# A change to a kernel

A Trainium2 kernel in Tile. Each change is traced through the code before it is run; then its result is given, and at the end why.

## The inputs

From the reference program:

~~~python
D_MODEL = 2048
BATCH = 1
SEQ = 256
DEPTH = 2
GRID_W = 64
HEAD_DIM = 128
N_MIX_HEADS = 12
N_KV_HEADS = 4
N_MEM_HEADS = 4
N_MEM = 256
NA_WIN_H = 8
NA_WIN_W = 16
Q_BLOCK = 128
D_FF = 4 * D_MODEL
ROPE_THETA = 10000.0
EPS = 1e-6
N_MIXERS = 2
N_A_LAYERS = (DEPTH + 1) // N_MIXERS
N_B_LAYERS = DEPTH // N_MIXERS
MIX_WIDTH = N_MIX_HEADS * HEAD_DIM
KV_WIDTH = N_KV_HEADS * HEAD_DIM
MEM_WIDTH = N_MEM_HEADS * HEAD_DIM
A_IN_WIDTH = 3 * MIX_WIDTH + MEM_WIDTH
B_IN_WIDTH = MIX_WIDTH + 2 * KV_WIDTH + MEM_WIDTH
CAT_WIDTH = MIX_WIDTH + MEM_WIDTH
kernel_name = "hybrid_natten_axialgqa_encoder"
_drawn_inputs = setup_inputs
def setup_inputs(seed: int = 0) -> dict:
    key = jax.random.key(seed)
    ks = jax.random.split(key, 16)
    f32 = jnp.float32
    def dense(k, shape, fan_in):
        return jax.random.normal(k, shape, f32) * (fan_in ** -0.5)
    def gain(k, shape):
        return 1.0 + 0.02 * jax.random.normal(k, shape, f32)
    return {
        "x": jax.random.normal(ks[0], (BATCH, SEQ, D_MODEL), f32),
        "mem": jax.random.normal(ks[1], (BATCH, N_MEM, D_MODEL), f32),
        "mem_norm": gain(ks[2], (D_MODEL,)),
        "attn_norm": gain(ks[3], (DEPTH, D_MODEL)),
        "mlp_norm": gain(ks[4], (DEPTH, D_MODEL)),
        "a_w_in": dense(ks[5], (N_A_LAYERS, D_MODEL, A_IN_WIDTH), D_MODEL),
        "a_rpb": 0.1 * jax.random.normal(ks[6], (N_A_LAYERS, N_MIX_HEADS, 2 * NA_WIN_H - 1, 2 * NA_WIN_W - 1), f32),
        "b_w_in": dense(ks[7], (N_B_LAYERS, D_MODEL, B_IN_WIDTH), D_MODEL),
        "b_q_norm": gain(ks[8], (N_B_LAYERS, HEAD_DIM)),
        "b_k_norm": gain(ks[9], (N_B_LAYERS, HEAD_DIM)),
        "w_mem_kv": dense(ks[10], (DEPTH, D_MODEL, 2 * MEM_WIDTH), D_MODEL),
        "w_o": dense(ks[11], (DEPTH, CAT_WIDTH, D_MODEL), CAT_WIDTH),
        "w_up": dense(ks[12], (DEPTH, D_MODEL, D_FF), D_MODEL),
        "w_down": dense(ks[13], (DEPTH, D_FF, D_MODEL), D_FF),
        "final_norm": gain(ks[14], (D_MODEL,)),
    }
def setup_inputs(seed=0):
    import zlib
    import numpy as np
    out = dict(_drawn_inputs(seed))
    spreads = {}
    factors = {'mem_norm': 8.0,
     'attn_norm': 7.34,
     'a_rpb': 3.061,
     'b_q_norm': 8.0,
     'b_k_norm': 8.0,
     'final_norm': 2.789}
    for name, (base, spread) in spreads.items():
        noise = np.random.default_rng([zlib.crc32(name.encode()), seed]).standard_normal(out[name].shape)
        drawn = base * np.exp(spread * noise) if base else spread * noise
        out[name] = __import__('jax').numpy.asarray(drawn.astype(out[name].dtype))
    for name, factor in factors.items():
        out[name] = (out[name] * factor).astype(out[name].dtype)
    return out
~~~

## The kernel

This version passes the check below. Lines that stand in the diff are not repeated here, as marked.

~~~python
import math
from contextlib import ExitStack
import numpy as np
import concourse.bass as bass
import concourse.tile as tile
from concourse import mybir
from concourse._compat import with_exitstack
F32 = mybir.dt.float32
F32R = mybir.dt.float32r
AF = mybir.ActivationFunctionType
ALU = mybir.AluOpType
AX = mybir.AxisListType
P = 128
D = 2048
SEQ = 256
NT = SEQ // P
KT = D // P
DFF = 8192
HD = 128
NH = 12
NKV = 4
NMH = 4
GRID_W = 64
WIN_H, WIN_W = 8, 16
ROWS = SEQ // GRID_W
THETA = 10000.0
EPS = 1e-6
SCALE = HD**-0.5
CH = 2048
HALF = CH // 2
# ... lines 31 to 42 stand in the diff
    def __init__(self, kind, src, acts, first, last, start, done):
        self.kind, self.src, self.acts = kind, src, acts
        self.first, self.last, self.start, self.done = first, last, start, done
@with_exitstack
def encoder_kernel(ctx: ExitStack, tc: tile.TileContext, t: dict, out: bass.AP):
    nc = tc.nc
    const = ctx.enter_context(tc.tile_pool(name="const", bufs=1))
    wpool = ctx.enter_context(tc.tile_pool(name="wpool", bufs=1))
# ... lines 51 to 76 stand in the diff
    pending: list = []
    LOOK = 3
    def prep_to(n):
        while state["prep"] < min(n, 2 * len(plan)):
            i = state["prep"]
# ... lines 82 to 94 stand in the diff
        pending.append((state["tick"] + n, fn, args))
    def tick():
        state["tick"] += 1
        while True:
            due = [x for x in pending if x[0] <= state["tick"]]
            if not due:
# ... lines 101 to 139 stand in the diff
        plan.append(Work("S", src, acts, 0, True, start, done))
    def add_m(srcs, acts, done):
        box = {}
        for c, src in enumerate(srcs):
            def start(w, c=c):
                if c == 0:
                    box["ps"] = [ps_acc.tile([P, 512], F32, tag="acc", name="ps_m") for _ in range(NT)]
                w.ps = box["ps"]
            plan.append(Work("M", src, acts, c * 4, c == len(srcs) - 1, start, done))
    def split(dst_hi, dst_lo, src):
        nc.scalar.activation(dst_hi, src, AF.Copy)
        nc.vector.tensor_tensor(dst_lo, src, dst_hi.bitcast(F32), op=ALU.subtract)
    def rstd_of(ss, n, name):
        w = ss.shape[-1]
        v = small.tile([P, w], F32, tag="rs_v", name=f"{name}_v")
        nc.vector.tensor_scalar(v, ss, 1.0 / n, EPS, op0=ALU.mult, op1=ALU.add)
        r = small.tile([P, w], F32, tag="rs_r", name=f"{name}_r")
        nc.gpsimd.tensor_tensor(r, v, mhalf[:, :w], op=ALU.pow)
        return r
    def transposed(dst, srcs, ks, which):
        for a in range(0, len(ks), 2):
            pt = ps_att.tile([P, 2, SEQ], F32, tag="att", name="pt_n")
            for b, k in enumerate(ks[a : a + 2]):
# ... lines 163 to 184 stand in the diff
        s = work.tile([P, SEQ], F32, tag="sum_s", name=f"{name}_s")
        nc.vector.tensor_tensor(s, ps[:, :SEQ], a, op=ALU.add)
        return s
    def attend(qT, kT, v, head, cat, bias=None, gap=1):
# ... lines 189 to 195 stand in the diff
        if bias is not None:
            over = bass.AP(tensor=bias.tensor, offset=bias.offset,
                           ap=[bias.ap[0], [2 * GRID_W, NT], [1, SEQ]])
            nc.vector.scalar_tensor_tensor(sc, sc_ps, SCALE, over, op0=ALU.mult, op1=ALU.add)
            nc.vector.tensor_reduce(nm, sc, axis=AX.X, op=ALU.max, negate=True)
            src, scale = sc, 1.0
        else:
            mx = small.tile([P, NT], F32, tag="mx", name="mx")
            nc.vector.tensor_reduce(mx, sc_ps, axis=AX.X, op=ALU.max)
            nc.vector.tensor_scalar(nm, mx, -SCALE, None, op0=ALU.mult)
            src, scale = sc_ps, SCALE
        for s in range(NT):
            nc.scalar.activation(sc[:, s, :], src[:, s, :], AF.Exp, bias=nm[:, s : s + 1], scale=scale,
                                 accum_out=sm[:, s : s + 1])
        rs = small.tile([P, NT], F32, tag="rs", name="rs")
        nc.vector.reciprocal(rs, sm)
        for s in range(NT):
            nc.vector.tensor_scalar(sc[:, s, :], sc[:, s, :], rs[:, s : s + 1], None, op0=ALU.mult)
        later(gap, attend2, sc, v, head, cat, gap)
    def attend2(sc, v, head, cat, gap):
        pt = ps_att.tile([P, NT, SEQ], F32, tag="att", name="pt_a")
        for s in range(NT):
# ... lines 218 to 294 stand in the diff
        for hd in range(g * GH, (g + 1) * GH):
            add_s(t["w_aq"][hd], get("nT"), a_q_done(hd))
# ... lines 297 to 304 stand in the diff
        s = small.tile([P, NT], F32, tag="ss0", name="ss_t")
        nc.vector.tensor_reduce(s, ssq[which], axis=AX.X, op=ALU.add)
        return s
    def o_done(layer, nb):
        def f(w):
            which = 2 * layer
            for i in range(NT):
                hs = h[:, i, nb * 512 : (nb + 1) * 512]
                nc.vector.tensor_tensor(hs, w.ps[i], hs, op=ALU.add)
                sum_squares(which, i, nb)
            if nb == 0:
                box["hT"] = big.tile([P, KT, 512], F32R, tag="big", name=f"hT{layer}")
            later(1, transposed, box["hT"], [h[:, i, :] for i in range(NT)],
                  list(range(nb * 4, nb * 4 + 4)), (G_M0, G_M1)[layer])
            if nb == 3:
                def inv():
                    v = small.tile([P, NT], F32, tag="rs_v", name="mlp_v")
                    nc.vector.tensor_scalar(v, total(which), 1.0 / D, EPS, op0=ALU.mult, op1=ALU.add)
                    box["inv"] = keep.tile([P, NT], F32, tag="inv", name="inv")
                    nc.vector.reciprocal(box["inv"], v)
                later(2, inv)
        return f
    def up_done(layer, part, m):
        def f(w):
            if m == 0 and part == 0:
                box["h1"] = big.tile([P, KT, 512], F32R, tag="big", name=f"h1_{layer}")
            h1 = box["h1"]
            s = summed(w.ps, "up")
# ... lines 333 to 339 stand in the diff
                hs = h[:, i, nb * 512 : (nb + 1) * 512]
                nc.vector.scalar_tensor_tensor(hs, w.ps[i], box["inv"][:, i : i + 1], hs,
                                               op0=ALU.mult, op1=ALU.add)
# ... lines 343 to 359 stand in the diff
        for part in range(PARTS):
            for m in range(KT):
# ... lines 362 to 383 stand in the diff
            for b in range(2):
# ... lines 385 to 393 stand in the diff
            nc.scalar.activation(y.rearrange("p a b -> p (a b)"), w.ps[i], AF.Copy, scale=box["rstd"][:, i : i + 1])
            y2 = work.tile([P, 4, HD], F32, tag="b_y2", name="b_y2")
            nc.scalar.activation(y2, y, AF.Square)
            ss = small.tile([P, 4], F32, tag="b_ss", name="b_ss")
            nc.vector.tensor_reduce(ss, y2, axis=AX.X, op=ALU.add)
            r = rstd_of(ss, HD, "b_r")
            nc.vector.tensor_tensor(y, y, r[:, :, None].to_broadcast([P, 4, HD]), op=ALU.mult)
            o = work.tile([P, 4, HD], F32, tag="b_o", bufs=3, name="b_o")
            nc.vector.tensor_tensor(o, y, cg[:, i, None, :].to_broadcast([P, 4, HD]), op=ALU.mult)
            yv = y.rearrange("p h (a b c) -> p h a b c", a=2, b=2)
            y2v = y2.rearrange("p h (a b c) -> p h a b c", a=2, b=2)
            sv = sg[:, i, :].rearrange("p (a b c) -> p a b c", a=2, b=2)
            for a in range(2):
                for b in range(2):
                    nc.vector.tensor_tensor(y2v[:, :, a, b, :], yv[:, :, a, 1 - b, :],
                                            sv[:, None, a, b, :].to_broadcast([P, 4, 32]), op=ALU.mult)
            nc.vector.tensor_tensor(o, o, y2, op=ALU.add)
# ... lines 411 to 436 stand in the diff
        for i in range(NT):
# ... lines 438 to 467 stand in the diff
def m_chunks(w):
# ... lines 469 to 474 stand in the diff
    nh = rpb.shape[0]
    cols = np.arange(GRID_W)
    c0 = np.clip(cols - WIN_W // 2, 0, GRID_W - WIN_W)
    inside = (cols[None, :] >= c0[:, None]) & (cols[None, :] < c0[:, None] + WIN_W)
    dc = np.clip(cols[None, :] - cols[:, None] + WIN_W - 1, 0, 2 * WIN_W - 2)
    res = np.full((nh, 2, GRID_W, BJ, GRID_W), MASKED, np.float32)
    for r in range(2):
        for j in range(BJ):
            dr = j + ROWS + 1 - r
            res[:, r, :, j, :] = np.where(inside[None], rpb[:, dr][:, dc], np.float32(MASKED))
    return res.reshape(nh, P, BJ * GRID_W)
def rope_angles():
    tok = np.arange(SEQ)
    half = HD // 2
    inv = np.power(np.float32(THETA), -np.arange(0, half, 2, dtype=np.float32) / np.float32(half)).astype(np.float32)
    row = (tok // GRID_W).astype(np.float32)[:, None] * inv
    col = (tok % GRID_W).astype(np.float32)[:, None] * inv
    ang = np.concatenate([row, row, col, col], axis=1)
    sign = np.repeat(np.array([-1, 1, -1, 1], np.float32), half // 2)
    return np.cos(ang).astype(np.float32), (np.sin(ang) * sign).astype(np.float32)
def kernel(**inputs):
    import concourse.bacc as _bacc
    from concourse.bass_utils import run_bass_kernel_spmd as _run
    a = {k: np.asarray(v) for k, v in inputs.items()}
    a_in, b_in = a["a_w_in"][0], a["b_w_in"][0]
    mix, memw = NH * HD, NMH * HD
    cos, sin = rope_angles()
    def by_tile(x):
# ... lines 503 to 516 stand in the diff
        "w_aq": s_chunks(a_in[:, :mix]),
        "w_ak": s_chunks(a_in[:, mix : 2 * mix]),
        "w_av": m_chunks(a_in[:, 2 * mix : 3 * mix]),
        "w_aqm": s_chunks(a_in[:, 3 * mix :]),
        "w_b": m_chunks(b_in),
    }
    for i in range(2):
        arrays[f"w_km{i}"] = s_chunks(a["w_mem_kv"][i][:, :memw])
        arrays[f"w_vm{i}"] = m_chunks(a["w_mem_kv"][i][:, memw:])
        arrays[f"w_o{i}"] = m_chunks(a["w_o"][i])
        arrays[f"w_up{i}"] = s_chunks(a["w_up"][i])
        arrays[f"w_down{i}"] = m_chunks(a["w_down"][i])
    nc = _bacc.Bacc("TRN2", target_bir_lowering=False, num_devices=1)
    t = {
        n: nc.dram_tensor(f"in_{n}", v.shape, mybir.dt.from_np(v.dtype), kind="ExternalInput").ap()
        for n, v in arrays.items()
    }
    out = nc.dram_tensor("out_0", (SEQ, D), F32, kind="ExternalOutput").ap()
    with tile.TileContext(nc) as tc:
        encoder_kernel(tc, t, out)
    r = _run(nc, [{f"in_{n}": v for n, v in arrays.items()}], core_ids=[0])
    return r.results[0]["out_0"].reshape(1, SEQ, D)
~~~

## The check

Each version is built for the chip and then run in the instruction-level simulator with its race detector on. The run must end, and the outputs must be finite and agree with the reference within bounds. A version can fail by a data race, a semaphore race, a deadlock, NaN or inf, wrong values, a read of memory that it has not written, or a refusal by the build. The simulator fills memory that was never written with NaN and refuses most reads of bytes that still belong to an earlier tile. Tile gives a tile its slot at its first write; tiles of one tag take their slots in the order in which the code first writes them, while other ready work may be reordered; a deadlock over slots is found when the kernel is built. The race detector takes semaphore waits and drains, with what follows from them, as order. Queue order serves between TensorE's matmuls and transposes, except in the row-tile case below; on another engine it does not order a compute instruction's write after an earlier compute instruction's read, whatever the distance. It also counts as data races, when nothing orders them, two engines on one PSUM bank and 32-partition quadrant, reads included; two matmuls from different row tiles of one tiling mode into one bank and quadrant; and two Pool instructions in which different Q7 cores both read or both write the same 16 partitions, the cores being counted from each operand's start partition. A wait on an engine's compute instruction covers its earlier compute instructions. Most reads of SBUF or PSUM bytes last written under another tensor's name are refused, padding included.

## Change 1, to the kernel above

~~~diff
--- before.py
+++ after.py
@@ -31,12 +31,12 @@
 PARTS = 4
 MASKED = -1e30
 C_ID = 0
-C_G = C_ID + P
-C_COS = C_G + 5 * KT
+C_COS = C_ID + P
 C_SIN = C_COS + NT * HD
 C_QN = C_SIN + NT * HD
 C_KN = C_QN + HD
 C_END = C_KN + HD
+XW = KT * SEQ
 G_MEM, G_A0, G_A1, G_M0, G_M1 = range(5)
 BJ = ROWS + 2
 class Work:
@@ -51,26 +51,23 @@
     big = ctx.enter_context(tc.tile_pool(name="big", bufs=2))
     keep = ctx.enter_context(tc.tile_pool(name="keep", bufs=1))
     work = ctx.enter_context(tc.tile_pool(name="work", bufs=2))
-    small = ctx.enter_context(tc.tile_pool(name="small", bufs=4))
+    small = ctx.enter_context(tc.tile_pool(name="small", bufs=3))
     ps_acc = ctx.enter_context(tc.tile_pool(name="ps_acc", bufs=4, space=bass.MemoryType.PSUM))
     ps_att = ctx.enter_context(tc.tile_pool(name="ps_att", bufs=4, space=bass.MemoryType.PSUM))
-    mem_raw = []
-    for i in range(NT):
-        m = wpool.tile([P, CH], F32, tag="raw", bufs=3, name=f"mem{i}")
-        nc.sync.dma_start(m, t["mem"][i * P : (i + 1) * P, :])
-        mem_raw.append(m)
+    gains = const.tile([P, 5 * KT], F32, name="gains")
+    nc.scalar.dma_start(gains, t["gains"])
+    h = keep.tile([P, NT, D], F32, name="h")
+    mem0 = h.rearrange("p a b -> p (a b)")
+    for j in range(8):
+        nc.scalar.dma_start(mem0[:, j * 512 : (j + 1) * 512], t["memT"][:, j * 512 : (j + 1) * 512])
     cst = const.tile([P, C_END], F32, name="cst")
-    nc.scalar.dma_start(cst, t["cst"])
-    h = keep.tile([P, NT, D], F32, name="h")
-    for i in range(NT):
-        nc.scalar.dma_start(h[:, i, :], t["x"][i * P : (i + 1) * P, :])
     ident = cst[:, C_ID : C_ID + P]
+    ones = work.tile([P, P], F32, tag="pT", name="ones")
+    nc.gpsimd.memset(ones, 1.0)
     mhalf = const.tile([P, 8], F32, name="mhalf")
-    nc.vector.memset(mhalf, -0.5)
-    sq = const.tile([P, 512], F32, name="sq")
+    nc.gpsimd.memset(mhalf, -0.5)
     def gain(which, k):
-        c = C_G + which * KT + k
-        return cst[:, c : c + 1]
+        return gains[:, which * KT + k : which * KT + k + 1]
     plan: list[Work] = []
     halves = []
     state = {"prep": 0, "tick": 0}
@@ -82,13 +79,18 @@
             c, hf = divmod(i, 2)
             if hf == 0:
                 raw = wpool.tile([P, CH], F32, tag="raw", bufs=3, name=f"raw{c}")
-                nc.sync.dma_start(raw, plan[c].src)
+                step = 512 if c == 0 else CH
+                for a in range(0, CH, step):
+                    nc.sync.dma_start(raw[:, a : a + step], plan[c].src[:, a : a + step])
                 state["raw"] = raw
             r = state["raw"][:, hf * HALF : (hf + 1) * HALF]
             hi = wpool.tile([P, HALF], F32R, tag="hi", bufs=4, name=f"hi{i}")
-            nc.scalar.activation(hi, r, AF.Copy)
             lo = wpool.tile([P, HALF], F32R, tag="lo", bufs=4, name=f"lo{i}")
-            nc.vector.tensor_tensor(lo, r, hi.bitcast(F32), op=ALU.subtract)
+            step = 512 if c == 0 else HALF
+            for a in range(0, HALF, step):
+                nc.scalar.activation(hi[:, a : a + step], r[:, a : a + step], AF.Copy)
+                nc.vector.tensor_tensor(lo[:, a : a + step], r[:, a : a + step],
+                                        hi[:, a : a + step].bitcast(F32), op=ALU.subtract)
             halves.append((hi, lo))
             state["prep"] += 1
     def later(n, fn, *args):
@@ -101,39 +103,50 @@
                 return
             pending.remove(due[0])
             due[0][1](*due[0][2])
+    def m_products(w, hf, i, hi, lo):
+        acts = w.acts()
+        for j in range(2):
+            k = w.first + hf * 2 + j
+            s = slice(j * 512, (j + 1) * 512)
+            ah = acts[:, k, i * P : (i + 1) * P]
+            al = acts[:, k, SEQ + i * P : SEQ + (i + 1) * P]
+            nc.tensor.matmul(w.ps[i], ah, hi[:, s], start=k == 0, stop=False)
+            nc.tensor.matmul(w.ps[i], ah, lo[:, s], start=False, stop=False)
+            nc.tensor.matmul(w.ps[i], al, hi[:, s], start=False, stop=k == KT - 1)
+    def s_products(w, hf, hi, lo):
+        acts, ps = w.acts(), w.ps
+        for j in range(KT // 2):
+            k = hf * (KT // 2) + j
+            s = slice(j * P, (j + 1) * P)
+            nc.tensor.matmul(ps, hi[:, s], acts[:, k, :], start=k == 0, stop=False)
+            nc.tensor.matmul(ps[:, SEQ:], lo[:, s], acts[:, k, :SEQ], start=False, stop=k == KT - 1)
     def run_plan():
         n = 0
-        for c, w in enumerate(plan):
+        for w in plan[:-2]:
             if w.start is not None:
                 w.start(w)
-            acts = w.acts()
             for hf in range(2):
                 prep_to(n + LOOK)
                 hi, lo = halves[n]
                 halves[n] = None
                 if w.kind == "S":
-                    ps = w.ps
-                    for j in range(KT // 2):
-                        k = hf * (KT // 2) + j
-                        s = slice(j * P, (j + 1) * P)
-                        nc.tensor.matmul(ps, hi[:, s], acts[:, k, :], start=k == 0, stop=False)
-                        nc.tensor.matmul(ps[:, SEQ:], lo[:, s], acts[:, k, :SEQ],
-                                         start=False, stop=k == KT - 1)
+                    s_products(w, hf, hi, lo)
                 else:
-                    for j in range(2):
-                        k = w.first + hf * 2 + j
-                        s = slice(j * 512, (j + 1) * 512)
-                        st, sp = k == 0, k == KT - 1
-                        for i in range(NT):
-                            ah = acts[:, k, i * P : (i + 1) * P]
-                            al = acts[:, k, SEQ + i * P : SEQ + (i + 1) * P]
-                            nc.tensor.matmul(w.ps[i], ah, hi[:, s], start=st, stop=False)
-                            nc.tensor.matmul(w.ps[i], ah, lo[:, s], start=False, stop=False)
-                            nc.tensor.matmul(w.ps[i], al, hi[:, s], start=False, stop=sp)
+                    for i in range(NT):
+                        m_products(w, hf, i, hi, lo)
                 n += 1
                 if hf == 1 and w.last:
                     w.done(w)
                 tick()
+        for i in range(NT):
+            for c, w in enumerate(plan[-2:]):
+                w.start(w)
+                for hf in range(2):
+                    m = n + 2 * c + hf
+                    prep_to(m + LOOK)
+                    m_products(w, hf, i, *halves[m])
+            plan[-1].done(plan[-1], i)
+            tick()
     def add_s(src, acts, done):
         def start(w):
             w.ps = ps_acc.tile([P, 512], F32, tag="acc", name="ps_s")
@@ -163,22 +176,19 @@
                 for i in range(NT):
                     nc.tensor.transpose(pt[:, b, i * P : (i + 1) * P], srcs[i][:, k * P : (k + 1) * P], ident)
             for b, k in enumerate(ks[a : a + 2]):
-                g = gain(which, k)
-                nc.scalar.activation(dst[:, k, :SEQ], pt[:, b, :], AF.Copy, scale=g)
-                nc.vector.scalar_tensor_tensor(dst[:, k, SEQ:], pt[:, b, :], g, dst[:, k, :SEQ].bitcast(F32),
-                                               op0=ALU.mult, op1=ALU.subtract)
-    def normed(rows, which, name):
-        dst = big.tile([P, KT, 512], F32R, tag="big", name=name)
-        ss = small.tile([P, NT], F32, tag="ss0", name=f"{name}_ss")
-        ys = []
-        for i in range(NT):
-            y = wpool.tile([P, CH], F32, tag="raw", bufs=3, name=f"{name}_y{i}")
-            nc.scalar.activation(y, rows[i], AF.Square, accum_out=ss[:, i : i + 1])
-            r = rstd_of(ss[:, i : i + 1], D, name)
-            nc.vector.tensor_scalar(y, rows[i], r, None, op0=ALU.mult)
-            ys.append(y)
-        transposed(dst, ys, list(range(KT)), which)
-        return dst
+                split_pair(dst, pt[:, b, :], which, k)
+    def split_pair(dst, src, which, k):
+        g = gain(which, k)
+        nc.scalar.activation(dst[:, k, :SEQ], src, AF.Copy, scale=g)
+        nc.vector.scalar_tensor_tensor(dst[:, k, SEQ:], src, g, dst[:, k, :SEQ].bitcast(F32),
+                                       op0=ALU.mult, op1=ALU.subtract)
+    def along_free(r, res):
+        dg = work.tile([P, NT, P], F32, tag="sc", bufs=3, name="diag")
+        for i in range(NT):
+            nc.vector.tensor_scalar(dg[:, i, :], ident, r[:, i : i + 1], None, op0=ALU.mult)
+        pt = ps_att.tile([P, 512], F32, tag="att", name="pt_r")
+        nc.tensor.matmul(pt[:, :SEQ], ones, dg.rearrange("p a b -> p (a b)"), start=True, stop=True)
+        nc.vector.tensor_copy(res, pt[:, :SEQ])
     def summed(ps, name):
         a = work.tile([P, SEQ], F32, tag="sum_a", name=f"{name}_a")
         nc.scalar.activation(a, ps[:, SEQ:], AF.Copy)
@@ -189,7 +199,10 @@
         sc_ps = ps_att.tile([P, NT, SEQ], F32, tag="att", name="sc_ps")
         for s in range(NT):
             i = NT - 1 - s
-            nc.tensor.matmul(sc_ps[:, s, :], qT[:, i * P : (i + 1) * P], kT, start=True, stop=True)
+            qh, ql = qT[:, i * P : (i + 1) * P], qT[:, SEQ + i * P : SEQ + (i + 1) * P]
+            nc.tensor.matmul(sc_ps[:, s, :], qh, kT[:, :SEQ], start=True, stop=False)
+            nc.tensor.matmul(sc_ps[:, s, :], qh, kT[:, SEQ:], start=False, stop=False)
+            nc.tensor.matmul(sc_ps[:, s, :], ql, kT[:, :SEQ], start=False, stop=True)
         sc = work.tile([P, NT, SEQ], F32, tag="sc", bufs=3, name="sc")
         nm = small.tile([P, NT], F32, tag="nm", name="nm")
         sm = small.tile([P, NT], F32, tag="sm", name="sm")
@@ -218,77 +231,135 @@
             i = NT - 1 - s
             for k in range(NT):
                 nc.tensor.transpose(pt[:, k, i * P : (i + 1) * P], sc[:, s, k * P : (k + 1) * P], ident)
-        pT = work.tile([P, NT, SEQ], F32, tag="pT", name="pT")
-        nc.scalar.activation(pT, pt, AF.Copy)
+        pT = work.tile([P, 2, NT, SEQ], F32R, tag="pT", name="pT")
+        split(pT[:, 0], pT[:, 1], pt)
         later(gap, attend3, pT, v, head, cat)
     def attend3(pT, v, head, cat):
         av = ps_att.tile([P, 512], F32, tag="att", name="av")
         for k in range(NT):
-            nc.tensor.matmul(av[:, :SEQ], v(k), pT[:, k, :], start=k == 0, stop=k == NT - 1)
+            nc.tensor.matmul(av[:, :SEQ], v(0, k), pT[:, 0, k, :], start=k == 0, stop=False)
+            nc.tensor.matmul(av[:, :SEQ], v(0, k), pT[:, 1, k, :], start=False, stop=False)
+            nc.tensor.matmul(av[:, :SEQ], v(1, k), pT[:, 0, k, :], start=False, stop=k == NT - 1)
         split(cat[:, head, :SEQ], cat[:, head, SEQ:], av[:, :SEQ])
     box: dict = {}
-    km = [keep.tile([P, NMH, SEQ], F32, tag=f"km{i}", name=f"km{i}") for i in range(2)]
-    vm = [keep.tile([P, NT, NMH * HD], F32, tag=f"vm{i}", name=f"vm{i}") for i in range(2)]
-    def km_done(layer, hd):
-        def f(w):
-            s = summed(w.ps, "km")
-            nc.vector.tensor_copy(km[layer][:, hd, :], s)
-        return f
-    def vm_done(layer):
-        def f(w):
-            for i in range(NT):
-                nc.scalar.activation(vm[layer][:, i, :], w.ps[i], AF.Copy)
-        return f
+    ssq = [keep.tile([P, NT, 4], F32, name=f"ssq{i}") for i in range(4)]
     def get(name):
         return lambda: box[name]
-    for layer in range(2):
+    def keys(name):
+        return keep.tile([P, NMH, 512], F32R, tag="keys", name=name)
+    def values(pool, tag, name):
+        return pool.tile([P, 2, NT, 512], F32R, tag=tag, name=name)
+    def head_of(v, hd):
+        return lambda part, kt: v[:, part, kt, hd * HD : (hd + 1) * HD]
+    def put_values(v, ps, scale=None):
+        for i in range(NT):
+            if scale is None:
+                split(v[:, 0, i, :], v[:, 1, i, :], ps[i])
+            else:
+                r = scale[:, i : i + 1]
+                nc.scalar.activation(v[:, 0, i, :], ps[i], AF.Copy, scale=r)
+                nc.vector.scalar_tensor_tensor(v[:, 1, i, :], ps[i], r, v[:, 0, i, :].bitcast(F32),
+                                               op0=ALU.mult, op1=ALU.subtract)
+    def km_done(layer, hd):
+        def f(w):
+            if layer == 0:
+                later((5, 4, 2, 1)[hd], put, w)
+            else:
+                put(w)
+        def put(w):
+            if hd == 0:
+                box["km"] = keys("km")
+            s = summed(w.ps, "km")
+            nc.vector.tensor_tensor(s, s, box["mem_row"], op=ALU.mult)
+            split(box["km"][:, hd, :SEQ], box["km"][:, hd, SEQ:], s)
+        return f
+    def vm_done(w):
+        box["vm"] = values(keep, "values", "vm")
+        put_values(box["vm"], w.ps, box["mem_col"])
+    def add_mem(layer):
         for hd in range(NMH):
             add_s(t[f"w_km{layer}"][hd], get("memT"), km_done(layer, hd))
-        add_m([t[f"w_vm{layer}"][c] for c in range(4)], get("memT"), vm_done(layer))
-        if layer == 0:
-            prev = plan[-1].done
-            def x_norm(w, prev=prev):
-                prev(w)
-                box["nT"] = normed([h[:, i, :] for i in range(NT)], G_A0, "nT0")
-            plan[-1].done = x_norm
+        add_m([t[f"w_vm{layer}"][c] for c in range(4)], get("memT"), vm_done)
+    mem_sq = work.tile([P, 512], F32, tag="b_o", bufs=3, name="mem_sq")
+    def mem_squares(j):
+        m = mem0[:, j * 512 : (j + 1) * 512]
+        if j == 0:
+            nc.scalar.activation(mem_sq, m, AF.Square)
+        else:
+            y = work.tile([P, 512], F32, tag="b_y", name="mem_y")
+            nc.scalar.activation(y, m, AF.Square)
+            nc.vector.tensor_tensor(mem_sq, mem_sq, y, op=ALU.add)
+    def mem_stats():
+        pt = ps_att.tile([P, 512], F32, tag="att", name="pt_m")
+        for i in range(NT):
+            for b in range(2):
+                nc.tensor.matmul(pt[:, i : i + 1], mem_sq[:, b * SEQ + i * P : b * SEQ + (i + 1) * P], ones[:, :1],
+                                 start=b == 0, stop=b == 1)
+        box["mem_col"] = keep.tile([P, NT], F32, name="mem_col")
+        nc.vector.tensor_copy(box["mem_col"], rstd_of(pt[:, :NT], D, "mem"))
+        box["mem_row"] = keep.tile([P, SEQ], F32, name="mem_row")
+        along_free(box["mem_col"], box["mem_row"])
+    def mem_again(j):
+        if j == 0:
+            box["memT"] = big.tile([P, KT, 512], F32R, tag="big", name="memT1")
+        m = work.tile([P, 2, SEQ], F32, tag="sc", bufs=3, name="mem_p")
+        nc.sync.dma_start(m, t["memT"][:, j * 512 : (j + 1) * 512].rearrange("p (a b) -> p a b", a=2))
+        for b in range(2):
+            split_pair(box["memT"], m[:, b, :], G_MEM, 2 * j + b)
+    def x_load():
+        for i in range(NT):
+            nc.sync.dma_start(h[:, i, :], t["x"][i * P : (i + 1) * P, :])
+        box["xT"] = []
+        for a in range(2):
+            y = work.tile([P, 8, SEQ], F32, tag="l4", name="xT")
+            nc.sync.dma_start(y.rearrange("p a b -> p (a b)"), t["xT"][:, a * XW // 2 : (a + 1) * XW // 2])
+            box["xT"].append(y)
+    def x_stats():
+        ss = small.tile([P, NT], F32, tag="ss0", name="x_ss")
+        for i in range(NT):
+            for b in range(4):
+                sq = work.tile([P, 512], F32, tag="b_y2", name="sq")
+                nc.scalar.activation(sq, h[:, i, b * 512 : (b + 1) * 512], AF.Square, accum_out=ssq[0][:, i, b : b + 1])
+        nc.vector.tensor_reduce(ss, ssq[0], axis=AX.X, op=ALU.add)
+        box["x_row"] = work.tile([P, SEQ], F32, tag="b_o", bufs=3, name="x_row")
+        along_free(rstd_of(ss, D, "x"), box["x_row"])
+        box["nT"] = big.tile([P, KT, 512], F32R, tag="big", name="nT0")
+    def x_norm(j):
+        for k in (2 * j, 2 * j + 1):
+            y = box["xT"][k // 8][:, k % 8, :]
+            nc.vector.tensor_tensor(y, y, box["x_row"], op=ALU.mult)
+            split_pair(box["nT"], y, G_A0, k)
+    add_mem(0)
     GH = 4
     def a_v_done(g):
         def f(w):
-            v = work.tile([P, NT, GH * HD], F32, tag="l4", name="va")
-            for i in range(NT):
-                nc.scalar.activation(v[:, i, :], w.ps[i], AF.Copy)
-            box["v", g] = v
+            box["v", g] = values(work, "l4", "va")
+            put_values(box["v", g], w.ps)
         return f
     def a_q_done(hd):
         def f(w):
-            q = work.tile([P, SEQ], F32, tag="b_y", name="qT")
-            a = work.tile([P, SEQ], F32, tag="sum_a", name="q_a")
-            nc.scalar.activation(a, w.ps[:, SEQ:], AF.Copy)
-            nc.vector.tensor_tensor(q, w.ps[:, :SEQ], a, op=ALU.add)
+            q = work.tile([P, 512], F32R, tag="b_y", name="qT")
+            s = summed(w.ps, "q")
+            split(q[:, :SEQ], q[:, SEQ:], s)
             box["q", hd] = q
         return f
     def a_k_done(hd):
         def f(w):
-            k = work.tile([P, SEQ], F32, tag="b_y2", name="kT")
-            a = work.tile([P, SEQ], F32, tag="sum_a", name="k_a")
-            nc.scalar.activation(a, w.ps[:, SEQ:], AF.Copy)
-            nc.vector.tensor_tensor(k, w.ps[:, :SEQ], a, op=ALU.add)
+            k = work.tile([P, 512], F32R, tag="b_y2", name="kT")
+            s = summed(w.ps, "k")
+            split(k[:, :SEQ], k[:, SEQ:], s)
             if hd == 0:
                 box["cat"] = big.tile([P, KT, 512], F32R, tag="big", name="cat0")
             b = work.tile([P, BJ * GRID_W], F32, tag="b_o", bufs=3, name="bias")
             nc.sync.dma_start(b, t["bias"][hd])
-            v = box["v", hd // GH]
-            later(1, attend, box.pop(("q", hd)), k,
-                  lambda kt: v[:, kt, (hd % GH) * HD : (hd % GH + 1) * HD], hd, box["cat"], b)
+            later(1, attend, box.pop(("q", hd)), k, head_of(box["v", hd // GH], hd % GH), hd, box["cat"], b)
         return f
     def a_qm_done(hd):
         def f(w):
-            q = work.tile([P, SEQ], F32, tag="b_y", name="qmT")
-            a = work.tile([P, SEQ], F32, tag="sum_a", name="q_a")
-            nc.scalar.activation(a, w.ps[:, SEQ:], AF.Copy)
-            nc.vector.tensor_tensor(q, w.ps[:, :SEQ], a, op=ALU.add)
-            later(1, attend, q, km[0][:, hd, :],
-                  lambda kt: vm[0][:, kt, hd * HD : (hd + 1) * HD], NH + hd, box["cat"])
+            q = work.tile([P, 512], F32R, tag="b_y", name="qmT")
+            s = summed(w.ps, "qm")
+            split(q[:, :SEQ], q[:, SEQ:], s)
+            later(1, attend, q, box["km"][:, hd, :], head_of(box["vm"], hd), NH + hd, box["cat"])
         return f
     for g in range(NH // GH):
         add_m([t["w_av"][g * 4 + c] for c in range(4)], get("nT"), a_v_done(g))
@@ -297,8 +368,8 @@
             add_s(t["w_ak"][hd], get("nT"), a_k_done(hd))
     for hd in range(NMH):
         add_s(t["w_aqm"][hd], get("nT"), a_qm_done(hd))
-    ssq = [keep.tile([P, NT, 4], F32, name=f"ssq{i}") for i in range(4)]
     def sum_squares(which, i, nb):
+        sq = work.tile([P, 512], F32, tag="b_y2", name="sq")
         nc.scalar.activation(sq, h[:, i, nb * 512 : (nb + 1) * 512], AF.Square,
                              accum_out=ssq[which][:, i, nb : nb + 1])
     def total(which):
@@ -333,7 +404,20 @@
             r = work.tile([P, SEQ], F32, tag="pT", name="relu2")
             nc.vector.scalar_tensor_tensor(r, s, 0.0, s, op0=ALU.max, op1=ALU.mult)
             split(h1[:, m, :SEQ], h1[:, m, SEQ:], r)
-        return f
+            if part == PARTS - 1 and m == KT - 1:
+                if layer == 0:
+                    for j in range(8):
+                        later(2 + 3 * j, mem_again, j)
+                else:
+                    later(2, load_gf)
+        return f
+    def load_gf():
+        box["gf"] = big.tile([P, D], F32, tag="big", name="gf")
+        nc.sync.dma_start(box["gf"], bass.AP(tensor=t["gf"].tensor, offset=t["gf"].offset, ap=[[0, P], [1, D]]))
+    def times_gf(nb):
+        s = slice(nb * 512, (nb + 1) * 512)
+        for i in range(NT):
+            nc.vector.tensor_tensor(h[:, i, s], h[:, i, s], box["gf"][:, s], op=ALU.mult)
     def down_done(layer, part, nb):
         def f(w):
             for i in range(NT):
@@ -343,17 +427,36 @@
             if part == PARTS - 1:
                 for i in range(NT):
                     sum_squares(2 * layer + 1, i, nb)
-                if layer == 0:
-                    if nb == 0:
+                if layer == 1:
+                    later(1, times_gf, nb)
+                elif nb == 3:
+                    def f2():
                         box["nT"] = big.tile([P, KT, 512], F32R, tag="big", name="nT1")
-                    later(1, transposed, box["nT"], [h[:, i, :] for i in range(NT)],
-                          list(range(nb * 4, nb * 4 + 4)), G_A1)
-                    if nb == 3:
-                        def f2():
-                            box["rstd"] = keep.tile([P, NT], F32, name="rstd1")
-                            nc.vector.tensor_copy(box["rstd"], rstd_of(total(1), D, "n1"))
-                        later(2, f2)
-        return f
+                        box["rstd"] = keep.tile([P, NT], F32, name="rstd1")
+                        nc.vector.tensor_copy(box["rstd"], rstd_of(total(1), D, "n1"))
+                    later(1, f2)
+                    for b in range(4):
+                        later(2 + 2 * b, lambda b=b: transposed(box["nT"], [h[:, i, :] for i in range(NT)],
+                                                                list(range(b * 4, b * 4 + 4)), G_A1))
+        return f
+    def finish(w, i):
+        last = slice(D - 512, D)
+        hs = h[:, i, last]
+        nc.vector.scalar_tensor_tensor(hs, w.ps[i], box["inv"][:, i : i + 1], hs, op0=ALU.mult, op1=ALU.add)
+        sum_squares(3, i, 3)
+        s = small.tile([P, 1], F32, tag="ss0", name="ss_f")
+        nc.vector.tensor_reduce(s, ssq[3][:, i, :], axis=AX.X, op=ALU.add)
+        r = rstd_of(s, D, "fin")
+        nc.vector.scalar_tensor_tensor(hs, hs, r, box["gf"][:, last], op0=ALU.mult, op1=ALU.mult)
+        for a in range(3):
+            p = h[:, i, a * 512 : (a + 1) * 512]
+            if a == 2:
+                nc.vector.tensor_scalar(p, p, r, None, op0=ALU.mult)
+            else:
+                nc.scalar.activation(p, p, AF.Copy, scale=r)
+        for a in (0, 3, 2, 1):
+            c = slice(a * 512, (a + 1) * 512)
+            (nc.sync if a > 1 else nc.scalar).dma_start(out[i * P : (i + 1) * P, c], h[:, i, c])
     def add_tail(layer):
         for nb in range(4):
             add_m([t[f"w_o{layer}"][nb * 4 + c] for c in range(4)], get("cat"), o_done(layer, nb))
@@ -362,22 +465,21 @@
                 add_s(t[f"w_up{layer}"][part * KT + m], get("hT"), up_done(layer, part, m))
             for nb in range(4):
                 add_m([t[f"w_down{layer}"][(part * 4 + nb) * 4 + c] for c in range(4)], get("h1"),
-                      down_done(layer, part, nb))
+                      finish if layer == 1 and part == PARTS - 1 and nb == 3 else down_done(layer, part, nb))
     add_tail(0)
-    def rope_tables():
-        for name, c in (("q", C_QN), ("k", C_KN)):
-            g = cst[:, c : c + HD]
-            cg = keep.tile([P, NT, HD], F32, name=f"cos_{name}")
-            sg = keep.tile([P, NT, HD], F32, name=f"sin_{name}")
-            gs = g.rearrange("p (a b c) -> p a b c", a=2, b=2)
-            for i in range(NT):
-                nc.vector.tensor_tensor(cg[:, i, :], cst[:, C_COS + i * HD : C_COS + (i + 1) * HD], g, op=ALU.mult)
-                s = cst[:, C_SIN + i * HD : C_SIN + (i + 1) * HD].rearrange("p (a b c) -> p a b c", a=2, b=2)
-                d = sg[:, i, :].rearrange("p (a b c) -> p a b c", a=2, b=2)
-                for b in range(2):
-                    nc.vector.tensor_tensor(d[:, :, b, :], s[:, :, b, :], gs[:, :, 1 - b, :], op=ALU.mult)
-            box["rope", name] = (cg, sg)
-    later(4, rope_tables)
+    def rope_tables(name, c):
+        g = cst[:, c : c + HD]
+        cg = keep.tile([P, NT, HD], F32, tag="cos", name=f"cos_{name}")
+        sg = keep.tile([P, NT, HD], F32, tag="sin", name=f"sin_{name}")
+        gs = g.rearrange("p (a b c) -> p a b c", a=2, b=2)
+        for i in range(NT):
+            nc.vector.tensor_tensor(cg[:, i, :], cst[:, C_COS + i * HD : C_COS + (i + 1) * HD], g, op=ALU.mult)
+            s = cst[:, C_SIN + i * HD : C_SIN + (i + 1) * HD].rearrange("p (a b c) -> p a b c", a=2, b=2)
+            d = sg[:, i, :].rearrange("p (a b c) -> p a b c", a=2, b=2)
+            for b in range(2):
+                nc.vector.tensor_tensor(d[:, :, b, :], s[:, :, b, :], gs[:, :, 1 - b, :], op=ALU.mult)
+        box["rope"] = (cg, sg)
+    later(20, rope_tables, "k", C_KN)
     def heads_T(src, nh, dst):
         for a in range(0, nh, 2):
             pt = ps_att.tile([P, 2, SEQ], F32, tag="att", name="pt_h")
@@ -385,9 +487,9 @@
                 for i in range(NT):
                     nc.tensor.transpose(pt[:, b, i * P : (i + 1) * P],
                                         src[i][:, (a + b) * HD : (a + b + 1) * HD], ident)
-            nc.scalar.activation(dst[:, a : a + 2, :], pt, AF.Copy)
-    def normed_heads(w, kind):
-        cg, sg = box["rope", kind]
+            split(dst[:, a : a + 2, :SEQ], dst[:, a : a + 2, SEQ:], pt)
+    def normed_heads(w):
+        cg, sg = box["rope"]
         outs = []
         for i in range(NT):
             y = work.tile([P, 4, HD], F32, tag="b_y", name="b_y")
@@ -411,26 +513,23 @@
             outs.append(o.rearrange("p a b -> p (a b)"))
         return outs
     def b_k_done(w):
-        outs = normed_heads(w, "k")
-        box["kT"] = keep.tile([P, NKV, SEQ], F32, tag="km0", name="kT1")
+        outs = normed_heads(w)
+        box["kT"] = keys("kT1")
         later(1, heads_T, outs, NKV, box["kT"])
+        later(3, rope_tables, "q", C_QN)
     def b_v_done(w):
-        v = keep.tile([P, NT, NKV * HD], F32, tag="vm0", name="vb")
-        for i in range(NT):
-            nc.scalar.activation(v[:, i, :], w.ps[i], AF.Copy, scale=box["rstd"][:, i : i + 1])
-        box["vb"] = v
+        box["vb"] = values(keep, "values", "vb")
+        put_values(box["vb"], w.ps, box["rstd"])
     def b_q_done(blk):
         def f(w):
-            outs = normed_heads(w, "q")
-            qT = work.tile([P, 4, SEQ], F32, tag="l4", name="qT1")
-            if blk == 0:
-                box["cat"] = big.tile([P, KT, 512], F32R, tag="big", name="cat1")
+            outs = normed_heads(w)
+            qT = work.tile([P, 4, 512], F32R, tag="l4", name="qT1")
             later(2, heads_T, outs, 4, qT)
             for j in range(4):
                 hd = blk * 4 + j
                 kv = hd // (NH // NKV)
                 later(3 + j, attend, qT[:, j, :], box["kT"][:, kv, :],
-                      lambda kt, kv=kv: box["vb"][:, kt, kv * HD : (kv + 1) * HD], hd, box["cat"])
+                      head_of(box["vb"], kv), hd, box["cat"])
         return f
     def b_qm_done(w):
         outs = []
@@ -438,30 +537,41 @@
             y = work.tile([P, 4, HD], F32, tag="b_y", name="b_ym").rearrange("p a b -> p (a b)")
             nc.scalar.activation(y, w.ps[i], AF.Copy, scale=box["rstd"][:, i : i + 1])
             outs.append(y)
-        qT = work.tile([P, 4, SEQ], F32, tag="l4", name="qmT1")
+        qT = work.tile([P, 4, 512], F32R, tag="l4", name="qmT1")
+        box["cat"] = big.tile([P, KT, 512], F32R, tag="big", name="cat1")
         def go():
             heads_T(outs, NMH, qT)
             for j in range(NMH):
-                later(1 if j < 2 else 2, attend, qT[:, j, :], km[1][:, j, :],
-                      lambda kt, j=j: vm[1][:, kt, j * HD : (j + 1) * HD], NH + j, box["cat"])
+                later(1 if j < 2 else 2, attend, qT[:, j, :], box["km"][:, j, :],
+                      head_of(box["vm"], j), NH + j, box["cat"])
         later(1, go)
     def blocks(nb):
         return [t["w_b"][nb * 4 + c] for c in range(4)]
+    add_mem(1)
+    add_m(blocks(5), get("nT"), b_qm_done)
     add_m(blocks(3), get("nT"), b_k_done)
     add_m(blocks(4), get("nT"), b_v_done)
     for blk in range(3):
         add_m(blocks(blk), get("nT"), b_q_done(blk))
-    add_m(blocks(5), get("nT"), b_qm_done)
     add_tail(1)
-    box["memT"] = normed(mem_raw, G_MEM, "memT")
+    box["memT"] = big.tile([P, KT, 512], F32R, tag="big", name="memT0")
+    for j in range(8):
+        if j == 1:
+            prep_to(1)
+        if j == 4:
+            prep_to(2)
+        for k in (2 * j, 2 * j + 1):
+            split_pair(box["memT"], mem0[:, k * SEQ : (k + 1) * SEQ], G_MEM, k)
+    for j in range(8):
+        later(1 + j // 2, mem_squares, j)
+    later(2, lambda: nc.sync.dma_start(cst, t["cst"]))
+    later(5, mem_stats)
+    later(5, x_load)
+    later(8, x_stats)
+    for j in range(8):
+        later(9 + j // 2, x_norm, j)
     run_plan()
     assert not pending, pending
-    gf = wpool.tile([P, CH], F32, tag="raw", bufs=3, name="gf")
-    nc.sync.dma_start(gf, bass.AP(tensor=t["gf"].tensor, offset=t["gf"].offset, ap=[[0, P], [1, D]]))
-    r = rstd_of(total(3), D, "fin")
-    for i in range(NT):
-        nc.vector.scalar_tensor_tensor(h[:, i, :], h[:, i, :], r[:, i : i + 1], gf, op0=ALU.mult, op1=ALU.mult)
-        nc.sync.dma_start(out[i * P : (i + 1) * P, :], h[:, i, :])
 def s_chunks(w):
     n = w.shape[1] // P
     return np.ascontiguousarray(w.reshape(KT, P, n, P).transpose(2, 1, 0, 3)).reshape(n, P, CH)
@@ -469,6 +579,8 @@
     k, n = w.shape
     x = w.reshape(k // D, 4, 4, P, n // 512, 512).transpose(0, 4, 1, 3, 2, 5)
     return np.ascontiguousarray(x).reshape(-1, P, CH)
+def by_feature(x):
+    return np.ascontiguousarray(x.T.reshape(KT, P, SEQ).transpose(1, 0, 2)).reshape(P, XW)
 def columns(v):
     return np.ascontiguousarray(v.reshape(KT, P).T)
 def expanded_bias(rpb):
@@ -503,14 +615,15 @@
         return x.reshape(NT, P, HD).transpose(1, 0, 2).reshape(P, NT * HD)
     cst = np.concatenate(
         [np.eye(P, dtype=np.float32)]
-        + [columns(v) for v in (a["mem_norm"], a["attn_norm"][0], a["attn_norm"][1], a["mlp_norm"][0], a["mlp_norm"][1])]
         + [by_tile(cos), by_tile(sin)]
         + [np.broadcast_to(a[n][0][None, :], (P, HD)) for n in ("b_q_norm", "b_k_norm")],
         axis=1,
     )
     arrays = {
         "x": np.ascontiguousarray(a["x"][0]),
-        "mem": np.ascontiguousarray(a["mem"][0]),
+        "xT": by_feature(a["x"][0]),
+        "memT": by_feature(a["mem"][0]),
+        "gains": np.concatenate([columns(v) for v in (a["mem_norm"], *a["attn_norm"], *a["mlp_norm"])], axis=1),
         "cst": np.ascontiguousarray(cst),
         "gf": np.ascontiguousarray(a["final_norm"]),
         "bias": expanded_bias(a["a_rpb"][0]),
~~~

### Trace

1. Hunks in order.
 - Constants: the gain columns leave `cst`; `XW` = 4096.
 - Head: `small` bufs 4 to 3; `mem0` is a view of `h`; new `gains`; `ones` in tag `pT`; `sq` leaves `const`.
 - `prep_to`: pieces of 512 for c == 0.
 - `run_plan`: `m_products`, `s_products`; the last two works run once per token tile i.
 - `split_pair`, `along_free` replace `normed`.
 - `attend`, `attend3`: three F32R products; `pT` is 4 KiB.
 - `keys`/`values` (keep, bufs 1) replace km/vm; delayed `put`; `mem_*`, `x_*` stages; va and qT1 are 8 KiB in `l4`.
 - `mem_again`, `load_gf`, `times_gf`, `finish`; nT1 transposes spread over ticks.
 - Rope tables in shared tags `cos`/`sin`; mem KV and block 5 move to the front of layer 1.
 - Host: `xT`, `memT`, `gains`.

2. Space, bytes per partition, small tiles padded to 32.
 - `big` 2×32768 = 65536. `wpool` 3×8192 + 8×4096 = 57344.
 - `keep`: h 16384, keys 8192, values 8192, cos and sin 2048, mem_row 1024, four ssq 128, inv, mem_col and rstd1 96: 36064.
 - `const`: 320 + 3584 + 32 = 3936.
 - `work`: pT 8192, sum_a and sum_s 4096, sc 6144, b_o 6144, b_y 4096, b_y2 4096, l4 16384: 49152.
 - `small`: 8 tags × 3 × 32 = 768.
 - Sum 212800. The Trainium skill's SBUF page leaves about 208 KiB = 212992. It fits, but only just; with bufs=4 it would be 213056. PSUM remains 4 + 4 banks.

3. Host layouts. `cst` is 128 + 256 + 256 + 128 + 128 = 896 columns, which is the new C_END. `gains` is mem, attn0, attn1, mlp0, mlp1, in the order of G_MEM..G_M1, 80 columns. `by_feature` puts feature k*128+p, token s at [p, k*256+s]; `mem0[:, k * SEQ : (k + 1) * SEQ]` reads that.

4. Start. `gains` and the eight `mem0` pieces are DMAed before `split_pair` reads them. Is `cst` read before its load, now at tick 2? The first `ident` use is `along_free` in `mem_stats` at tick 5, later in the code, so the dependency is a tracked RAW. `ones` and `mhalf` are written by memset at the top.

5. Does `x_load` overwrite `h` while mem is still wanted? It is due at 5; `mem_squares` run at ticks 1, 1, 2, 2 .. 4, 4 and the splits precede the plan. All go through tile `h`, so the WAR is tracked. Later mem reads come from DRAM in `mem_again`.

6. Memory statistics. `mem_sq` holds feature squares at column b*256+token. `mem_stats` multiplies [128 features, 128 tokens] by `ones[:, :1]` for b = 0, 1, giving [token, 1] in column i. The start for i = 1 clears the bank's bits, but column 0 is complete by then and data is not cleared, so it stands. `along_free`: ones.T @ diag gives r[n] on every partition. K is [feature, token] and takes `mem_row`; V is [token, feature] and takes `mem_col`. The scaling commutes with the projection.

7. Delayed `put` against four `acc` slots. Each item makes two ticks. Items 0..3 finish at state ticks 1, 3, 5, 7, so puts are due 6, 7, 7, 8. `mem_row` exists from tick 5. The V item's first matmul comes after tick 8, when all four `ps_s` have had their last read in the code. No slot wait points forward, and hd 0 creates `box["km"]` first.

8. X side. `x_load` fills both `l4` slots at tick 5; `x_stats` at 8; `x_norm` at 9..12. nT is first needed at item 8, after tick 16. va(0) takes `l4` near tick 24, after the xT tiles are dead. `ones` last reads at tick 8; attention's `pT` tiles come later. `ssq[0]` is overwritten by `accum_out` in `o_done` after its read in `x_stats`.

9. `big`, two slots, in first-write order: memT0, nT0, cat0 (memT0 dead after V), hT0 (nT0 dead), h1_0 (cat0 dead), memT1 (2 ticks after the last up item, hT0 dead), nT1 (after the last down item, h1_0 dead), cat1 (attend3 of block 5, memT1 dead since add_mem(1) ended), hT1, h1_1, gf (hT1 dead). `mem_again` runs at 2..23 ticks, inside the 32 ticks of the last down part. The nT1 transposes at +2..+8 precede its use after 16 ticks. No overlap of three.

10. `keys` and `values` with bufs=1. km1 and vm1 are read by the memory attends. With block 5 finishing at T, `go` is at T+1, attends at T+2 and T+3, attend2 up to T+4, attend3 up to T+5. kT1 is first written after T+8 and vb after T+16. cos_k is last read inside `b_k_done`; cos_q is written 3 ticks later and read by block 0 afterwards.

11. Do four attends overrun `sc` bufs=3? At T+3 the code has attend(2), attend(3), then attend2(0). sc(3) waits for sc(0), whose readers are transposes on TensorE writing pt_a(0). Those transposes do not depend on sc(3), and other ready work may pass it. At T+4, pT(2) waits for pT(0), read by attend3(0); `att` then needs pt_a(2), pt_a(3), av(0), av(1), exactly four. The bigger `pT` changes bytes, not slot count, so no cycle is formed.

12. Other `work` tags. qT in `b_y` and kT in `b_y2` are read one tick after the K item, and two are never exceeded. `sq` in `b_y2` is consumed at once. b_ym needs two `b_y` tiles until `go`, and nothing else writes the tag between. qT1 tiles come 8 ticks apart with attends at +3..+6.

13. Operand legality. q, k, v, pT are all F32R, written by `split` on ScalarE and VectorE; the fp32 products use fp32 on both sides. Each chain into `sc_ps[:, s]` and `av` starts and stops once. The group for s = 1 starts after s = 0 is complete. GpSimd sees only SBUF: `v` is copied out of PSUM by VectorE before `pow`.

14. Last two works. `w.start` with c = 2, 3 only sets `w.ps = box["ps"]`. k runs 8..15 for i = 0, then for i = 1; start is never true there and stop is at 15. The halves n..n+3 fill four `hi` slots; n+3 is prepared after half n-1's last matmul in the code. The second pass prepares nothing. `finish(0)` reads bank ps[0] while TensorE writes ps[1], another bank.

15. Final scaling. `times_gf` runs one tick after `sum_squares(3, i, nb)` for nb 0..2, so the squares are of unscaled h. `finish` adds column 3, forms r, scales the last 512 by r and gf, and the other three by r. All four column blocks are stored. The last `later` is for nb = 2, many ticks before the end, so `assert not pending` holds.

16. Weighing. The tightest items are the space of step 2 and the sc/pT overlap of step 11. The first closes by the sum with `bufs=3`, the second by readers that do not depend on the blocked write. The riskiest new access is the `x` DMA over `mem0` in `h`, closed by `later(1 + j // 2, mem_squares, j)` preceding `later(5, x_load)` on one tracked tile. The forecast is that the version passes.

Verdict before the run: it passes the check (chance of passing: 86 in 100).

### Result

The version read memory that it had not written, or went out of bounds.

~~~text
RuntimeError: Attempt to read data for sbuf tensor cat1_9838 (id: 1506) accessed memory that's potentially conflicting with
  - memT1_8665 (line 304, id: 1334)
~~~

## Trying a fix

The message refuses a read of `cat1` (id 1506) on bytes last written as `memT1` (id 1334, with line 304). `cat1` reuses that `big` slot, and some heads are read before being written. Let block 2 finish at tick T. Its attends start at T+3..T+6, so `attend3` writes heads 8..11 at T+5..T+8. The first `w_o1` matmuls read k = 8, 9 after tick T+5 and k = 10, 11 after T+6. Heads 9, 10 and 11 are therefore emitted after their reads. Before the change, block 5 gave eight ticks between; moving `add_m(blocks(5), get("nT"), b_qm_done)` forward removed them. With the work items and the chunks in their present order, a repair must write heads 8, 9 by T+5 and 10, 11 by T+6. Moving block 5 back would hold `km` and `vm` past kT1 and vb, which share their single slots; pairing the attends keeps the order.

~~~diff
--- before.py
+++ after.py
@@ -529,5 +529,5 @@
                 hd = blk * 4 + j
                 kv = hd // (NH // NKV)
-                later(3 + j, attend, qT[:, j, :], box["kT"][:, kv, :],
+                later(3 + j // 2, attend, qT[:, j, :], box["kT"][:, kv, :],
                       head_of(box["vb"], kv), hd, box["cat"])
         return f
~~~

Attends now start at T+3, T+3, T+4, T+4, so `attend3` writes heads 8, 9 at T+5 and heads 10, 11 at T+6, each before its matmul in the code. No tile grows. The new risk is four `sc` tiles on three slots, two attends per tick. `b_qm_done` already uses that pattern, one tick after `heads_T`, and that version was built. The other deferred writers checked, in layer 0 and for nT1, precede their readers. A hidden numerical fault remains possible. Chance of passing: 88 in 100.

The patched version passed the check.

The pass confirms the cure: with `3 + j // 2`, heads 8 to 11 of `cat1` are written before the matmuls that read them; the patched version was not run on a chip. It gives up the one-attend-per-tick spacing in all three blocks, though blocks 0 and 1 did not need it. The count leaves no spare tick: heads 8 and 9 end at T+5 and heads 10 and 11 at T+6, just before their reads. No other printed place is shown to need mending.

## Why change 1 failed

Tile draws its dependencies from the accesses already traced, so a read emitted before its write has no write to wait for. In the earlier kernel block 5's work stood between block 2's end and the tail, so block 2's delayed writes ran inside it, and that distance alone protected these lines. A chip would be harmed too: the matmul would multiply the slot's leftovers into the output.

The trace in hindsight. Step 12 stopped short: "qT1 tiles come 8 ticks apart with attends at +3..+6". It used those ticks only for tile slots and never added the two further ticks to `attend3`, nor compared the result with the `w_o` halves. Step 9 listed `cat1` by slot only and did not ask whether its heads were complete before `get("cat")` was read. Step 10 followed block 5's attends to T+5, but block 5 was no longer the last block before `add_tail(1)`.

In the earlier passing kernel block 5's own heads 12 to 15 were written within five ticks of the count at its own end, and read from half 6 (counting from 0), after the seventh. The printed `later(3 + j, attend, ...)`, `later(gap, ...)` and the chunk order in `add_m` gave the whole count before the run. Step 16 therefore named the wrong riskiest access. Step 13 is too wide in "written by `split`": with a scale, `put_values` writes vm and vb by its own two instructions, on the same two engines; the failure does not turn on that.

To carry over. When a change reorders work items around tick-delayed callbacks, count the ticks of the delayed writes of each item that now stands nearer to a consumer, and compare them, part by part, with the point in the code where that consumer reads each part.
